# A change to a kernel

A Trainium2 kernel in raw Bass. Each change is traced through the code before it is run; then its result is given, and at the end why.

## The inputs

From the reference program:

~~~python
D_MODEL = 2048
BATCH = 1
SEQ = 512
DEPTH = 1
P_DIM = 256
CONV_CH = 1024
CONV_WIDTH = 31
ATTN_HEADS = 8
ATTN_HEAD_DIM = 64
ATTN_V_DIM = 2 * ATTN_HEAD_DIM
Q_BLOCK = 128
N_BRANCHES = 2
PEER_HEADS = 8
PEER_N_KEYS = 128
PEER_N_EXPERTS = PEER_N_KEYS * PEER_N_KEYS
PEER_KEY_DIM = 256
PEER_HALF = PEER_KEY_DIM // 2
PEER_TOPK = 16
TOKEN_BLOCK = 128
LN_EPS = 1e-5
ALPHA = (2.0 * DEPTH) ** 0.25
BETA = (8.0 * DEPTH) ** -0.25
COL_CONV = 2 * CONV_CH
COL_Q = ATTN_HEADS * 2 * ATTN_HEAD_DIM
COL_K = ATTN_HEADS * 2 * ATTN_HEAD_DIM
COL_V = ATTN_HEADS * ATTN_V_DIM
COL_GATE = N_BRANCHES * D_MODEL
IN_COLS = COL_CONV + COL_Q + COL_K + COL_V + COL_GATE
SPLITS = (COL_CONV, COL_CONV + COL_Q, COL_CONV + COL_Q + COL_K, COL_CONV + COL_Q + COL_K + COL_V)
kernel_name = "hybrid_conv_diffattn_peer_deepnorm"
~~~

The reference program's inputs, by name, type and shape:

~~~text
x: float32 [1, 512, 2048]
p: float32 [1, 1, 512, 256]
w_in: float32 [1, 2048, 9216]
b_gate: float32 [1, 4096]
conv_dw_w: float32 [1, 31, 1, 1024]
conv_dw_b: float32 [1, 1024]
conv_ln_g: float32 [1, 1024]
conv_ln_b: float32 [1, 1024]
conv_w_out: float32 [1, 1024, 2048]
attn_lambda_q1: float32 [1, 64]
attn_lambda_k1: float32 [1, 64]
attn_lambda_q2: float32 [1, 64]
attn_lambda_k2: float32 [1, 64]
attn_subln_g: float32 [1, 128]
attn_w_o: float32 [1, 1024, 2048]
w_out: float32 [1, 2048, 2048]
ln1_g: float32 [1, 2048]
ln1_b: float32 [1, 2048]
peer_w_q: float32 [1, 2048, 2048]
peer_sub_keys: float32 [1, 8, 2, 128, 128]
peer_u: float32 [1, 16384, 2048]
peer_v: float32 [1, 16384, 2048]
ln2_g: float32 [1, 2048]
ln2_b: float32 [1, 2048]
ple_w_proj: float32 [1, 256, 2048]
ple_w_gate: float32 [1, 2048, 2048]
ple_b_gate: float32 [1, 2048]
~~~

## The kernel

This version passes the check below. Parts that the changes do not touch are left out, as marked.

~~~python
from contextlib import ExitStack
import concourse.bass as bass
from concourse import mybir
P = 128
F32 = mybir.dt.float32
F32R = mybir.dt.float32r
U32 = mybir.dt.uint32
ALU = mybir.AluOpType
ACT = mybir.ActivationFunctionType
AX = mybir.AxisListType
D = 2048
T = 512
TT = T // P
KD = D // P
CH = 1024
NH = 8
W = 31
NK = 128
TOPK = 16
PH = 8
ALPHA = 2.0 ** 0.25
LAM0 = 0.2
EPS = 1e-5
# ... lines 24 to 38 left out
B6 = B5 + 2 * U5
B7 = B6 + 2 * U6
B8 = B7 + 2 * U7
NB = B8 + 2 * U8
NU = NB // 2
AHEAD = 4
FIRST_GATE_TAIL = 3 * NH
TD = T - P
NX = 32
TU = TD - NX
NJ = P // NX
NP = PH * TOPK
NRT = 6
PRE = 10
POST = PRE + 8 * NRT
RING = 4
NXP = NP // NJ
NUP = NXP + NP
NTG = 24
TILE_DOTS = [j % 4 != 3 for j in range(32)]
POST_DOTS = [j % 5 != 4 and j < 20 for j in range(4 * (64 - POST))]
assert sum(TILE_DOTS) == NTG and NTG * NRT + sum(POST_DOTS) == NUP and NTG % RING == 0
assert NTG < NXP <= 2 * NTG
EARLY = [(NUP - 60) * j // (2 * NP) for j in range(2 * NP)]
LATE = [NUP - 60 + 50 * j // NP for j in range(NP)]
LEAD = 2
DVE_LO = B5 + 4 * PRE
C_BIAS, C_LNG, C_LNB, C_SLOPE, NCPAR = W, W + 1, W + 2, W + 3, W + 5
V_LN1G, V_LN1B, V_LN2G, V_LN2B, V_PLEB, V_BG, V_SUB = 0, 16, 32, 48, 64, 80, 112
NPV = 113
def build(nc, ws, xT, pT, cpar, pvec, lamT, keysT, u_tab, v_tab, out):
    out2 = out.rearrange("b t d -> (b t) d")
    gate_sp = nc.dram_tensor("gate_spill", (2 * KD, P, T), F32).ap()
    eg_sp = nc.dram_tensor("expert_spill", (NK, P, 2, TD), F32).ap()
    eg_flat = eg_sp.rearrange("k p c (t o) -> (k p c t) o", o=1)
    with ExitStack() as ctx:
        def sem(name):
            return ctx.enter_context(nc.semaphore(name))
        KB = 1024
        base = 16512
        size = 212832 - 64
        ctx.enter_context(nc.sbuf_tensor("arena", [P, size // 4], F32))
        def at(name, offset, shape, dt=F32):
            n = 4
            for s in shape[1:]:
                n *= s
            assert offset + n <= size, (name, offset + n, size)
            return nc.alloc_sbuf_tensor_at(name, shape, dt, offset=base + offset)
# ... lines 87 to 98 left out
        urows = at("urows", o_s, [P, RING, D])
        vrows = at("vrows", o_alo, [P, RING, D])
# ... lines 101 to 105 left out
        yacc = at("yacc", o_s + 24 * KB, [P, D])
# ... lines 107 to 110 left out
        def small(name, shape, dt=F32):
            n = 4
            for s in shape[1:]:
                n *= s
            t = at(name, c[0], shape, dt)
            c[0] += (n + 31) // 32 * 32
            return t
# ... lines 118 to 184 left out
        best = small("best", [P, TT, PH, TOPK])
        bpos = small("bpos", [P, TT, PH, TOPK], U32)
        k1f = small("k1f", [P, TT, PH, TOPK])
        k2f = small("k2f", [P, TT, PH, TOPK])
        cand2 = small("cand2", [P, TT, TOPK * TOPK])
        bnow = small("bnow", [P, TT, TOPK])
        pnow = small("pnow", [P, TT, TOPK], U32)
        pab = small("pab", [P, 2, TT, TOPK], U32)
        pabf = small("pabf", [P, 2, TT, TOPK])
        know = small("know", [P, 2, TT, TOPK])
        hot = small("hot", [P, TT, TOPK, TOPK])
        pick = small("pick", [P, TT, TOPK])
        i1n = small("i1n", [P, TT, PH, TOPK])
        i2n = small("i2n", [P, TT, PH, TOPK])
        gn = small("gn", [P, TT, PH, TOPK])
        gsum = small("gsum", [P, TT * PH])
        grcp = small("grcp", [P, TT * PH])
        assert c[0] <= o_c
        c[0] = o_phase
        gd = small("gd", [P, NP])
        idf = small("idf", [P, NP])
        idx = small("idx", [P, NP], U32)
        hd = small("hd", [P, NP])
        idxs = small("idxs", [P, RING, 8], U32)
        xg = small("xg", [P, 2, NXP])
        hx = small("hx", [P, NXP])
        goff = small("goff", [P, TD // P, NP], U32)
        gval = small("gval", [P, TD // P, NP])
        o_route = c[0]
        gflat = small("gflat", [P, TD // P, NP])
        gone = small("gone", [P, TD // P, NP])
        same = small("same", [P, NP])
        xsrc = small("xsrc", [P, 2, NP])
        c[0] = o_route
        hg = small("hg", [P, 2, 2, 2, TD])
        wt = small("wt", [P, TD])
        o_route_end = c[0]
        c[0] = max(c[0], o_after_ln + 8 * KB)
        hst = small("hst", [P, 2, TD])
        msum2 = at("msum2", c[0] - 3 * KB, [P, T])
        o_p = c[0]
        assert c[0] <= size
        c[0] = o_p
        pin = small("pin", [P, 2, T])
        assert c[0] <= size
        c[0] = o_after_ln
        sig = small("sig", [P, 2, T])
        yT = small("yT", [P, 2, T])
        yn = small("yn", [P, 2, TT, P])
        assert c[0] <= size
        ps = [ctx.enter_context(nc.psum_tensor(f"bank{i}", [P, T], F32)) for i in range(4)]
        quad = ctx.enter_context(nc.psum_tensor("quad", [P, D], F32))
# ... lines 237 to 241 left out
        blk_done = sem("blk_done")
# ... lines 243 to 279 left out
        zero_out = sem("zero_out")
        soft_in = sem("soft_in")
        soft_exp = sem("soft_exp")
        offs_ok = sem("offs_ok")
        sum_ok = sem("sum_ok")
        put = [sem(f"put{a}") for a in range(TD // P)]
        evac5 = sem("evac5")
        gelu_out = [sem("gelu_out0"), sem("gelu_out1")]
        hg_in = [sem(f"hg_in{i}") for i in range(2)]
        x1t_full = sem("x1t_full")
        x1e_full = sem("x1e_full")
        x1e_ok = sem("x1e_ok")
        xsrc_ok = sem("xsrc_ok")
        xg_in = sem("xg_in")
        hx_ok = sem("hx_ok")
        hx_gelu = sem("hx_gelu")
        hx_w = sem("hx_w")
        xw_in = sem("xw_in")
        idx_ok = sem("idx_ok")
        rows_in = [sem(f"rows_in{i}") for i in range(RING)]
        dots_ok = sem("dots_ok")
        hd_gelu = sem("hd_gelu")
        yacc_ok = sem("yacc_ok")
        yacc_full = sem("yacc_full")
        yacc_used = sem("yacc_used")
        w_ok = sem("w_ok")
        evac6 = sem("evac6")
        p_in = sem("p_in")
        p_ok = sem("p_ok")
        evac7 = sem("evac7")
        evac8 = sem("evac8")
        y_ok = sem("y_ok")
        yT_full = sem("yT_full")
        yn_ok = sem("yn_ok")
        out_done = [sem("out_done0"), sem("out_done1")]
        block = ctx.enter_context(nc.Block())
        @block.sync
        def _(sp):
            def load_unit(u, s):
                nxt = sp.snap(u + 2)
                sp.wait_ge(lo_done, 2 * u + 2)
                sp.dma_start(raw[:, s], ws[nxt]).then_inc(raw_in[s], 16)
# ... lines 322 to 338 left out
            def load_gates(j, s):
                j = sp.snap(j)
                sp.dma_start(gl[:, s, 0], gate_sp[j]).then_inc(gl_in[s], 16)
                sp.dma_start(gl[:, s, 1], gate_sp[j + KD]).then_inc(gl_in[s], 16)
# ... lines 343 to 355 left out
            def load_x(j, s):
                j = sp.snap(j)
                sp.dma_start(xr[:, s], xT[:, j]).then_inc(xr_in[s], 16)
# ... lines 359 to 370 left out
            def expert_loads(first, n):
                with sp.Fori(0, n) as i:
                    for s in range(2):
                        load_unit(2 * i + first + (B4 // 2 + s), s)
            def load_hg(k, s):
                k2 = sp.snap(k * 2)
                sp.dma_start(hg[:, s], eg_sp[bass.ds(k2, 2)].rearrange("k p c t -> p k c t")
                             ).then_inc(hg_in[s], 16)
            expert_loads(0, U4 // 2 + POST)
            for k in range(2 * (64 - POST)):
# ... lines 381 to 383 left out
                if k == 6:
                    for a in range(TD // P):
                        sp.wait_ge(put[a], 16 * NP)
                    for s in range(2):
                        sp.wait_ge(gelu_out[s], 16 * 4)
                    for s in range(2):
                        load_hg(s, s)
                if k in (9, 10):
                    sp.wait_ge(w_ok, 2 * (k - 7) - 2)
                    load_hg(k - 7, k - 9)
            def group_loads(g, first=False, hg_pairs=4):
                for k in range(8):
                    if first and k in (0, 2):
                        for s in range(2):
                            sp.wait_ge(gelu_out[s], 16 * (6 if k == 0 else U5 // 2))
                    if first and k == 0:
                        for pair in range(2):
# ... lines 401 to 418 left out
        def _(pool):
# ... lines 420 to 433 left out
            nc.gpsimd.affine_select(out=nd[:], in_=nd[:], compare_op=ALU.is_ge, fill=-1e30,
                                    base=T - P, pattern=[[-1, T]], channel_multiplier=1)
            pool.drain().then_inc(const_ok, 1)
            def lo_part(b, s):
                pool.wait_ge(hi_done, b + 1)
                nc.gpsimd.tensor_tensor(wlo[:, s], raw[:, s // 2, s % 2], whi[:, s].bitcast(F32),
                                        ALU.subtract).then_inc(lo_done, 1)
            def lo_parts(first, n):
                with pool.Fori(0, n // 4) as i:
                    for s in range(4):
                        lo_part(4 * i + (first + s), s)
            def spread_picks():
                pool.wait_ge(xsrc_ok, 1)
                for j in range(NJ):
                    pool.dma_start(xg[j * NX:(j + 1) * NX], xsrc[P - NX:P, :, j * NXP:(j + 1) * NXP]
                                   ).then_inc(xg_in, 16)
            def put_gate(a, n):
                if n == 0:
                    pool.wait_ge(offs_ok, 1)
                    pool.wait_ge(zero_out, 16 * NK // 4)
                pool.wait_ge(sum_ok, (n // TOPK * 2 + a) * TOPK + n % TOPK + 1 if a < 2 else 2 * NP + n + 1)
                if n % TOPK == 0 and n:
                    pool.wait_ge(put[a], 16 * n)
                nc.gpsimd.indirect_dma_start(
                    eg_flat, bass.IndirectOffsetOnAxis(ap=goff[:, a, n:n + 1], axis=0),
                    gval[:, a, n:n + 1], None).then_inc(put[a], 16)
            def extra_gates():
                pool.wait_ge(hx_w, 1)
                for j in range(NJ):
                    pool.dma_start(gone[P - NX:P, TU // P, j * NXP:(j + 1) * NXP],
                                   hx[j * NX:(j + 1) * NX]).then_inc(xw_in, 16)
            def put_gates(n):
                for j, at_row in enumerate(EARLY):
                    if at_row == n:
                        put_gate(j // TOPK % 2, j // (2 * TOPK) * TOPK + j % TOPK)
                if n == NTG * 3 + 2:
                    extra_gates()
                for j, at_row in enumerate(LATE):
                    if at_row == n:
                        put_gate(TU // P, j)
            def gather_rows(first, n_rows, table, rows, gates=False):
                for n in range(n_rows):
                    s = n % RING
                    pool.wait_ge(idx_ok, first + n + 1)
                    nc.gpsimd.indirect_dma_start(
                        rows[:, s], None, table,
                        bass.IndirectOffsetOnAxis(ap=idxs[:, s, 0:1], axis=0)).then_inc(rows_in[s], 16)
                    if gates:
                        put_gates(n)
            lo_parts(0, DVE_LO)
            spread_picks()
            gather_rows(0, NUP, u_tab, urows, gates=True)
            gather_rows(NUP, NP, v_tab, vrows)
            pool.wait_ge(lo_done, B7)
            lo_parts(B7, NB - B7)
        @block.tensor
        def _(pe):
            def three(ps_out, hi, lo, xh, xl, first, last):
                pe.matmul(ps_out, hi, xh, start=first, stop=False)
                pe.matmul(ps_out, hi, xl, start=False, stop=False)
                return pe.matmul(ps_out, lo, xh, start=False, stop=last)
            def one_block(b, s, bank, half, wait_x=None, n=T):
                pe.wait_ge(lo_done, b + 1)
                for k in range(8):
                    kk = 8 * half + k
                    if wait_x is not None:
                        pe.wait_ge(wait_x, kk + 1)
                    t = slice(k * P, (k + 1) * P)
                    mm = three(ps[bank][:, 0:n], whi[:, s, t], wlo[:, s, t], ahi[:, kk, 0:n],
                               alo[:, kk, 0:n], kk == 0, kk == KD - 1)
                mm.then_inc(blk_done, 1)
            def norm_mean(i, total):
                pe.wait_ge(ln[i]["sum"], 1)
                pe.matmul(ps_x[:], ones[:], total[:], start=True, stop=True).then_inc(ln[i]["mean"], 1)
            def first_units(b, wait_x):
                for half in range(2):
                    pe.wait_ge(lo_done, b + half + 3)
                    for k in range(8):
                        pe.wait_ge(wait_x, 8 * half + k + 1)
                        t, kk = slice(k * P, (k + 1) * P), 8 * half + k
                        for u in range(2):
                            mm = three(ps[u][:], whi[:, 2 * u + half, t], wlo[:, 2 * u + half, t],
                                       ahi[:, kk], alo[:, kk], kk == 0, kk == KD - 1)
                            if k == 7 and u == 0:
                                mm.then_inc(blk_done, 1)
                mm.then_inc(blk_done, 2)
            def norm_var(i, n):
                for k in range(n):
                    pe.wait_ge(ln[i]["sqr"], k + 1)
                    mm = pe.matmul(ps_o[:], ones[:], sq[:, k % 2], start=(k == 0), stop=(k == n - 1))
                    mm.then_inc(ln[i]["sqr_used"], 1)
            pe.wait_ge(const_ok, 1)
            pe.wait_ge(lam_prod, 1)
            pe.matmul(ps_x[:, 0:2], ones[0:64, :], lamp[:], start=True, stop=True).then_inc(lam_sum, 1)
            def scores(h, b):
                if b == 0:
                    pe.wait_ge(evac1, 8 * h + 4)
                else:
                    pe.wait_ge(s_free, 4 * h + b)
                for m in range(2):
                    r = slice(64 * m, 64 * m + 64)
                    mm = pe.matmul(ps_s[m][:, 0:(b + 1) * P], qT[r, b * P:(b + 1) * P],
                                   kT[r, 0:(b + 1) * P], start=True, stop=True)
                mm.then_inc(s_full, 1)
            def turn_v(h):
                pe.wait_ge(evac1, 8 * h + 5)
                for k in range(TT):
                    mm = pe.transpose(ps_o[:, k * P:(k + 1) * P], vT[:, k * P:(k + 1) * P], ident[:])
                mm.then_inc(vtr_full, 1)
            def turn_a(h, b):
                pe.wait_ge(a_ok, 4 * h + b + 1)
                if b >= 2:
                    pe.wait_ge(aT_ok, 4 * h + b - 1)
                for k in range(b + 1):
                    mm = pe.transpose(ps_t[b % 2][:, k * P:(k + 1) * P], aN[:, k * P:(k + 1) * P], ident[:])
                mm.then_inc(t_full, 1)
            def weigh_v(h, b):
                if b == 0:
                    pe.wait_ge(vn_ok, h + 1)
                pe.wait_ge(aT_ok, 4 * h + b + 1)
                for k in range(b + 1):
                    mm = pe.matmul(ps_o[:, b * P:(b + 1) * P], aT[:, b % 2, k * P:(k + 1) * P],
                                   vn[:, k], start=(k == 0), stop=(k == b))
                if b == TT - 1:
                    mm.then_inc(o_full, 1)
            def turn_o(h):
                pe.wait_ge(on_ok, h + 1)
                for k in range(TT):
                    mm = pe.transpose(ps_x[:, k * P:(k + 1) * P], on[:, k * P:(k + 1) * P], ident[:])
                mm.then_inc(oT_full, 1)
            pe.wait_ge(setup_ok, 1)
            def head(h, first=False):
                for n in range(16):
                    if n % 2 == 0:
                        pe.wait_ge(evac1, 8 * h + n // 2 + 1)
                    one_block(16 * h + n, n % 4, n // 2 % 2, n % 2,
                              wait_x=x_pair if first and n < 2 else None)
                    if n == 4:
                        scores(h, 0)
# ... lines 573 to 597 left out
            for n in range(2 * U1T):
# ... lines 599 to 606 left out
                if n == 7:
                    norm_var(0, NH)
            def branch_unit(j, s, wait_x=False):
                for half, (xh, xl) in enumerate(((swhi, swlo), (oThi, oTlo))):
                    pe.wait_ge(lo_done, 2 * j + (B2 + half + 1))
                    for k in range(8):
                        if wait_x and half == 0:
                            pe.wait_ge(ln[0]["lo_ok"], k + 1)
                        t = slice(k * P, (k + 1) * P)
                        w = 2 * s + half
                        mm = three(ps[w][:], whi[:, w, t], wlo[:, w, t], xh[:, k], xl[:, k], k == 0, k == 7)
                    mm.then_inc(blk_done, 1)
            pe.wait_ge(evac1, 2 + U1 + U1T)
            pe.wait_ge(oT_lo, NH)
            for s in range(2):
                branch_unit(s, s, wait_x=(s == 0))
            with pe.Fori(1, U2 // 2) as i:
                for s in range(2):
                    pe.wait_ge(evac2, 2 * i + s - 1)
                    branch_unit(2 * i + s, s)
            def out_unit(j, s, first=False):
                if not first:
                    pe.wait_ge(res_ok, j - 1)
                for half in range(2):
                    one_block(2 * j + (B3 + half), 2 * s + half, s, half,
                              wait_x=mix_ok if first and s == 0 else None)
            pe.wait_ge(evac2, U2)
            out_unit(0, 0, first=True)
# ... lines 635 to 640 left out
            def key_scores(hc, s):
                pe.wait_ge(evac4, hc + 1)
                for a in range(TT):
                    mm = pe.matmul(ps_s[s][:, a * P:(a + 1) * P], qs[:, s, a * P:(a + 1) * P],
                                   keys[:, hc], start=True, stop=True)
                mm.then_inc(sc_full, 1)
            def query_pair(i, second=False):
                for s in range(2):
                    for half in range(2):
                        one_block(4 * i + (B4 + 2 * s + half), 2 * s + half, s, half)
                        if second and s == 0 and half == 0:
                            pe.wait_ge(sc_free, 1)
                            key_scores(0, 0)
                        if half == 0:
                            pe.wait_ge(sc_free, 2 * i + s)
                            key_scores(2 * i + (s - 1), 1 - s)
# ... lines 657 to 663 left out
            def expert_step(i):
                for s in range(2):
                    pe.wait_ge(evac5, i * 2 + (s + 1))
                    for half in range(2):
                        one_block(i * 4 + (B5 + 2 * s + half), 2 * s + half, s, half, n=TU)
# ... lines 669 to 683 left out
            def value_group(g, q):
                for u in range(8):
                    pe.wait_ge(evac6, g * 8 + (u + 1))
                    for half in range(2):
                        b, s = g * 16 + (B6 + 2 * u + half), 2 * (u % 2) + half
                        pe.wait_ge(lo_done, b + 1)
                        for k in range(8):
# ... lines 691 to 693 left out
                            mm = three(ps[s][:, 0:TD], whi[:, s, t], wlo[:, s, t],
                                       xwhi[q][:, k], xwlo[q][:, k], k == 0, k == 7)
                        mm.then_inc(blk_done, 1)
            pe.wait_ge(evac5, 2 + U5)
            with pe.Fori(0, 8) as i:
                for q in range(2):
                    value_group(2 * i + q, q)
            def project(n, first_bank, after=None):
                pe.wait_ge(lo_done, B7 + n + 1)
                for j in range(4):
                    if n == 1:
                        pe.wait_ge(yacc_used, j + 1)
                    for k in range(2):
                        t = slice((2 * j + k) * P, (2 * j + k + 1) * P)
                        mm = three(ps[first_bank + j][:], whi[:, n, t], wlo[:, n, t],
                                   phi[:, k], plo[:, k], k == 0, k == 1)
                    if j == 1 and after is not None:
                        after()
                mm.then_inc(blk_done, 1)
            def mean_of_x2():
                pe.wait_ge(evac7, 8)
                norm_mean(2, msum2)
# ... lines 716 to 730 left out
            def turn_y(m, s):
                pe.wait_ge(y_ok, m + 1)
                pe.wait_ge(yn_ok, m + 1)
                for a in range(TT):
                    mm = pe.transpose(ps_t[s][:, a * P:(a + 1) * P], yT[:, s, a * P:(a + 1) * P], ident[:])
                mm.then_inc(yT_full, 1)
            def ple_pair(i, second=False):
                for s in range(2):
                    pe.wait_ge(evac8, 2 * i + (s - 1))
                    for half in range(2):
                        one_block(4 * i + (B8 + 2 * s + half), 2 * s + half, s, half)
                        if second and s == 0:
                            turn_y(half, half)
                        elif half == 0:
                            turn_y(2 * i + (s - 1), 1 - s)
# ... lines 746 to 752 left out
        def _(act):
            def hi_part(b, s, unit=None):
                nxt = b + AHEAD
                act.wait_ge(blk_done, b + 1)
                act.wait_ge(raw_in[s // 2], unit)
                act.activation(whi[:, s], raw[:, s // 2, s % 2], ACT.Copy).then_inc(hi_done, 1)
            def step(b, s):
                hi_part(b, s, (b - s) * 4 + 32)
            def norm_squares(i, n, src):
                for k in range(n):
                    act.wait_ge(ln[i]["cent"], k + 1)
                    if k >= 2:
                        act.wait_ge(ln[i]["sqr_used"], k - 1)
                    act.activation(sq[:, k % 2], src[:, k], ACT.Square).then_inc(ln[i]["sqr"], 1)
                act.wait_ge(ln[i]["sqr_used"], n)
                act.activation(std[:], ps_o[:], ACT.Sqrt, bias=eps[:], scale=1.0 / (n * P)
                               ).then_inc(ln[i]["std_ok"], 1)
            def norm_affine(i, n, dst, hi, func, gain, bias, between=None):
                for k in range(n):
                    if between is not None:
                        between(k)
                    act.wait_ge(ln[i]["scaled"], k + 1)
                    act.activation(dst[:, k], nrm[:, k % 2], func, bias=bias(k), scale=gain(k)
                                   ).then_inc(ln[i]["affine"], 1)
                    act.drain()
                    act.activation(hi[:, k], dst[:, k], ACT.Copy).then_inc(ln[i]["hi_ok"], 1)
# ... lines 779 to 792 left out
            def softmax_exp(h, b):
                act.wait_ge(max_ok, 4 * h + b + 1)
                n = (b + 1) * P
                for m in range(2):
                    e = act.activation(sc[:, m, 0:n], sc[:, m, 0:n], ACT.Exp, bias=nmx[:, m:m + 1],
                                       accum_out=sums[:, m:m + 1])
                act.drain().then_inc(exp_ok, 1)
            def take_aT(h, b):
                act.wait_ge(t_full, 4 * h + b + 1)
                n = (b + 1) * P
                act.copy(aT[:, b % 2, 0:n], ps_t[b % 2][:, 0:n]).then_inc(aT_ok, 1)
            def take_gate(g, bank, slot):
                act.activation(gout[:, slot], ps[bank][:], ACT.Sigmoid, bias=pv[:, bass.ds(g + V_BG, 1)]
                               ).then_inc(evac1, 1)
                act.drain()
                act.dma_start(gate_sp[g], gout[:, slot]).then_inc(gate_out[slot], 16)
            def take_o(h):
                act.wait_ge(oT_full, h + 1)
                act.activation(oTf[:], ps_x[:], ACT.Copy, scale=sub8[:])
                act.drain()
                act.activation(oThi[:, h], oTf[:], ACT.Copy).then_inc(oT_hi, 1)
            def head(h, first=False):
                for n in range(16):
                    step(16 * h + n, n % 4)
# ... lines 817 to 886 left out
            with act.Fori(0, PH) as i:
                for s in range(4):
                    step(4 * i + (B4 + s), s)
                    if s % 2 == 1:
                        act.copy(qs[:, s // 2], ps[s // 2][:]).then_inc(evac4, 1)
            def expert_step(i, first=False):
                for s in range(4):
                    step(i * 4 + (B5 + s), s)
                    if s % 2 == 1:
                        u = s // 2
                        if not first:
                            act.wait_ge(gelu_out[u], i * 16)
                        else:
                            act.activation(hst[:, u, TU:TD], ones[:, 0:NX], ACT.Copy)
                        act.activation(hst[:, u, 0:TU], ps[u][:, 0:TU], ACT.Gelu_apprx_tanh).then_inc(evac5, 1)
                        act.drain()
                        act.dma_start(eg_sp[i * 2 + u, :, 0], hst[:, u]).then_inc(gelu_out[u], 16)
            act.copy(x1e[:, :, TD:T].rearrange("p k (j t) -> p k j t", j=NJ),
                     res[:, :, TU:TD].unsqueeze(2).broadcast_to((P, KD, NJ, NX))).then_inc(x1e_ok, 1)
            expert_step(0, first=True)
            act.wait_ge(x1e_full, 1)
# ... lines 908 to 914 left out
            act.wait_ge(hx_ok, 1)
            act.activation(hx[:], hx[:], ACT.Gelu_apprx_tanh).then_inc(hx_gelu, 1)
            with act.Fori(PRE + 16, 64) as i:
                expert_step(i)
            act.wait_ge(dots_ok, 1)
            act.activation(hd[:], hd[:], ACT.Gelu_apprx_tanh).then_inc(hd_gelu, 1)
            with act.Fori(0, U6 // 2) as i:
                for s in range(4):
                    step(4 * i + (B6 + s), s)
            def take_e(n, first_bank):
                for j in range(4):
                    act.copy(eT[:, 4 * n + j], ps[first_bank + j][:]).then_inc(evac7, 1)
# ... lines 927 to 933 left out
            take_e(3, 2)
            def take_y(m, s, first=False):
                act.wait_ge(yT_full, m + 1)
                if not first:
                    act.wait_ge(out_done[s], (m - s) * 8)
                act.copy(yn[:, s].rearrange("p a b -> p (a b)"), ps_t[s][:]).then_inc(yn_ok, 1)
                act.drain()
                act.dma_start(out2.rearrange("(a p) (j d) -> j p a d", p=P, d=P)[m], yn[:, s]
                              ).then_inc(out_done[s], 16)
            def ple_pair(i, first=False, last=False):
                for s in range(4):
                    b = 4 * i + (B8 + s)
                    if last:
                        act.wait_ge(blk_done, b + 1)
                    else:
                        step(b, s)
# ... lines 950 to 952 left out
                    if s % 2 == 1:
                        u = s // 2
                        act.activation(sig[:, u], ps[u][:], ACT.Sigmoid,
                                       bias=pv[:, bass.ds(2 * i + (V_PLEB + u), 1)]).then_inc(evac8, 1)
            ple_pair(0, first=True)
            with act.Fori(1, U8 // 2 - 1) as i:
# ... lines 959 to 962 left out
        def _(dve):
# ... lines 964 to 979 left out
            def attention_weights(h, b):
# ... lines 981 to 987 left out
                dve.drain()
                dve.tensor_reduce(nmx[:], sc[:, :, 0:n], AX.X, ALU.max, negate=True).then_inc(max_ok, 1)
                dve.wait_ge(exp_ok, 4 * h + b + 1)
                dve.reciprocal(rcp[:], sums[:])
# ... lines 992 to 998 left out
                dve.scalar_tensor_tensor(aN[:, 0:n], sc[:, 0, 0:n], rcp[:, 0:1], sc[:, 1, 0:n],
                                         ALU.mult, ALU.add).then_inc(a_ok, 1)
            def o_low(h):
                dve.wait_ge(oT_hi, h + 1)
                dve.tensor_tensor(oTlo[:, h], oTf[:], oThi[:, h].bitcast(F32), ALU.subtract
                                  ).then_inc(oT_lo, 1)
            def head(h, first=False):
                dve.drain()
                dve.tensor_copy(cur[:], par[:, h])
# ... lines 1008 to 1037 left out
            o_low(NH - 1)
            def norm(i, n, src, after):
                dve.drain().then_inc(ln[i]["sum"], 1)
                dve.wait_ge(ln[i]["mean"], 1)
                for k in range(n):
                    dve.scalar_tensor_tensor(src[:, k], ps_x[:], -1.0 / (n * P), src[:, k],
                                             ALU.mult, ALU.add).then_inc(ln[i]["cent"], 1)
                dve.wait_ge(ln[i]["std_ok"], 1)
                dve.reciprocal(rstd[:], std[:])
# ... lines 1047 to 1056 left out
            def after_conv(k):
                dve.tensor_tensor(swlo[:, k], conv[:, k], swhi[:, k].bitcast(F32), ALU.subtract
                                  ).then_inc(ln[0]["lo_ok"], 1)
            norm(0, NH, conv, after_conv)
            dve.wait_ge(zero_out, 16 * NK // 4)
            with dve.Fori(0, U2 // 2) as i:
                for s in range(2):
                    dve.wait_ge(gl_in[s], 32 * i + 32)
                    dve.wait_ge(blk_done, 4 * i + (B2 + 2 * s + 2))
                    dve.tensor_tensor(gl[:, s, 0], gl[:, s, 0], ps[2 * s][:], ALU.mult)
                    dve.tensor_tensor(gl[:, s, 1], gl[:, s, 1], ps[2 * s + 1][:], ALU.mult).then_inc(evac2, 1)
# ... lines 1068 to 1072 left out
                    dve.tensor_tensor(alo[:, 2 * i + s], mt[:], ahi[:, 2 * i + s].bitcast(F32),
                                      ALU.subtract).then_inc(mix_ok, 1)
            def residual_pair(i, first=False):
                for s in range(2):
                    dve.wait_ge(xr_in[s], 16 * i + 16)
                    dve.wait_ge(blk_done, 4 * i + (B3 + 2 * s + 2))
                    dve.scalar_tensor_tensor(res[:, 2 * i + s], xr[:, s], ALPHA, ps[s][:],
                                             ALU.mult, ALU.add).then_inc(res_ok, 1)
                    dve.drain()
                    if first and s == 0:
                        dve.tensor_copy(msum[:], res[:, 0])
                    else:
                        dve.tensor_tensor(msum[:], msum[:], res[:, 2 * i + s], ALU.add)
# ... lines 1086 to 1088 left out
            def after_ln1(k):
                dve.tensor_tensor(alo[:, k], res[:, k], ahi[:, k].bitcast(F32), ALU.subtract
                                  ).then_inc(ln[1]["lo_ok"], 1)
            norm(1, KD, res, after_ln1)
            def best16(vals, idx, a, b):
                for t in range(TT):
                    dve.max(vals[:, t, 0:8], a[:, t])
# ... lines 1096 to 1159 left out
            dve.tensor_copy(idx[:], idf[:])
            dve.tensor_copy(gd[:], gn[:, last].rearrange("p h k -> p (h k)"))
            dve.drain()
            mine = TU // P
            assert TU % P == P - NX
            dve.scalar_tensor_tensor(idf[:], i1n[:, mine].rearrange("p h k -> p (h k)"), float(NK),
                                     i2n[:, mine].rearrange("p h k -> p (h k)"), ALU.mult, ALU.add)
            dve.tensor_copy(xsrc[:, 1], gn[:, mine].rearrange("p h k -> p (h k)"))
            dve.drain()
            dve.tensor_copy(xsrc[:, 0].bitcast(U32), idf[:])
            dve.drain().then_inc(xsrc_ok, 1)
            dense = slice(0, TD // P)
            dve.scalar_tensor_tensor(gflat[:].rearrange("p a n -> p (a n)"),
                                     i2n[:, dense].rearrange("p a h k -> p (a h k)"), float(NK),
                                     i1n[:, dense].rearrange("p a h k -> p (a h k)"), ALU.mult, ALU.add)
            dve.tensor_copy(gone[:].rearrange("p a n -> p (a n)"),
                            gn[:, dense].rearrange("p a h k -> p (a h k)"))
            dve.drain()
            for a in range(TD // P):
                dve.tensor_scalar(gflat[:, a], gflat[:, a], 2.0 * TD, gcol[:, a:a + 1], ALU.mult, ALU.add)
            dve.drain()
            dve.tensor_copy(goff[:].rearrange("p a n -> p (a n)"), gflat[:].rearrange("p a n -> p (a n)"))
            dve.drain().then_inc(offs_ok, 1)
            def lo_part(b, s):
                dve.wait_ge(hi_done, b + 1)
                dve.tensor_tensor(wlo[:, s], raw[:, s // 2, s % 2], whi[:, s].bitcast(F32),
                                  ALU.subtract).then_inc(lo_done, 1)
            def name_rows(n, s, extra=False):
                src = xg[:, 0, n:n + 1].bitcast(U32) if extra else idx[:, bass.ds(n, 1)]
                dve.tensor_copy(idxs[:, s, 0:1], src).then_inc(idx_ok, 1)
            def dot(n, m, s, more=True):
                dve.wait_ge(rows_in[s], 16 * m + 16)
                dve.scalar_tensor_tensor(urows[:, s], urows[:, s], 1.0, quad[:], ALU.mult, ALU.mult,
                                         accum_out=hd[:, bass.ds(n, 1)])
                dve.drain()
                if more:
                    name_rows(n + RING, s)
            def extra_dot(n):
                dve.wait_ge(rows_in[n % RING], 16 * (n // RING) + 16)
                rows = urows[:, n % RING].rearrange("p (k d) -> p k d", k=KD)
                dve.scalar_tensor_tensor(rows, rows, 1.0, x1e[:, :, TD:T], ALU.mult, ALU.mult,
                                         accum_out=hx[:, n:n + 1])
                dve.drain()
                if n + RING < NXP:
                    name_rows(n + RING, n % RING, extra=True)
                else:
                    name_rows(n + RING - NXP, n % RING)
                if n == NXP - 1:
                    dve.drain().then_inc(hx_ok, 1)
            def sum_gate(j):
                if j < 2 * NP:
                    a, n = j // TOPK % 2, j // (2 * TOPK) * TOPK + j % TOPK
                else:
                    a, n = TU // P, j - 2 * NP
                if j == 2 * NP:
                    dve.wait_ge(xw_in, 16 * NJ)
                dve.scalar_tensor_tensor(same[:], gflat[:, a], gflat[:, a, n:n + 1], gone[:, a], ALU.is_equal,
                                         ALU.mult, accum_out=gval[:, a, n:n + 1])
                dve.drain().then_inc(sum_ok, 1)
            def expert_tile(t, extra=False):
                n = 0
                def next_dot():
                    nonlocal n
                    if extra and NTG * t + n < NXP:
                        extra_dot(NTG * t + n)
                    else:
                        dot(NTG * t + (n - NXP), NTG // RING * t + n // RING, n % RING)
                    n += 1
                for j, with_dot in enumerate(TILE_DOTS):
                    lo_part(32 * t + (DVE_LO + LEAD + j), (j + LEAD) % 4)
                    m = 32 * t + j
                    for i in range(m * 8 // 3, (m + 1) * 8 // 3 if m < 96 else 0):
                        sum_gate(i)
                    for i in range(max(0, m - 112) * 8 // 3, (m - 111) * 8 // 3 if 112 <= m < 160 else 0):
                        sum_gate(2 * NP + i)
                    if with_dot:
                        next_dot()
            dve.wait_ge(xg_in, 16 * NJ)
            for n in range(RING):
                name_rows(n, n, extra=True)
            dve.wait_ge(x1e_ok, 2)
            dve.wait_ge(x1t_full, 1)
            dve.wait_ge(lo_done, DVE_LO)
            for j in range(LEAD):
                lo_part(DVE_LO + j, j)
            expert_tile(0, extra=True)
            expert_tile(1, extra=True)
            expert_tile(2)
            dve.wait_ge(hx_gelu, 1)
            dve.tensor_tensor(hx[:], hx[:], xg[:, 1], ALU.mult).then_inc(hx_w, 1)
            for t in range(3, NRT):
                expert_tile(t)
            n = NTG * NRT
            for j, with_dot in enumerate(POST_DOTS):
                if B5 + 4 * POST + LEAD + j < B6:
                    lo_part(B5 + 4 * POST + LEAD + j, (j + LEAD) % 4)
                if with_dot:
                    dot(n - NXP, n // RING, n % RING, more=n + RING < NUP)
                    n += 1
            dve.drain().then_inc(dots_ok, 1)
            def expert_weights(g, k, q):
                s = k // 2 % 2
                dve.drain()
                dve.wait_ge(hg_in[s], g * 32 + 16 * (k // 4 + 1))
                dve.tensor_tensor(wt[:], hg[:, s, k % 2, 0], hg[:, s, k % 2, 1], ALU.mult)
                dve.drain()
                dve.tensor_copy(xwhi[q][:, k], wt[:])
                dve.drain()
                dve.tensor_tensor(xwlo[q][:, k], wt[:], xwhi[q][:, k].bitcast(F32), ALU.subtract
                                  ).then_inc(w_ok, 1)
            def add_rows(n, m, s, first=False, more=True):
                dve.drain()
                dve.wait_ge(rows_in[s], 16 * m + (16 + 16 * NUP // RING))
                w = hd[:, bass.ds(n, 1)]
                if first:
                    dve.tensor_scalar(yacc[:], vrows[:, s], w, None, ALU.mult)
                else:
                    dve.scalar_tensor_tensor(yacc[:], vrows[:, s], w, yacc[:], ALU.mult, ALU.add)
                dve.drain()
                if more:
                    name_rows(n + RING, s)
            for k in range(8):
                expert_weights(0, k, 0)
                if k >= 5:
                    lo_part(B6 + k - 5, k - 5)
            lo_part(B6 + 3, 3)
            dve.wait_ge(blk_done, B6)
            for n in range(RING):
                name_rows(n, n)
            dve.wait_ge(p_in, 16)
            dve.tensor_copy(phi[:], pin[:])
            dve.drain()
            dve.tensor_tensor(plo[:], pin[:], phi[:].bitcast(F32), ALU.subtract).then_inc(p_ok, 1)
            dve.wait_ge(hd_gelu, 1)
            dve.tensor_tensor(hd[:], hd[:], gd[:], ALU.mult)
            def add_values(g, q, first=False, last=False):
                for u in range(8):
                    ahead = not last or u < 6
                    if not last:
                        if u == 0:
                            expert_weights(g + 1, 0, 1 - q)
                        if u < 7:
                            expert_weights(g + 1, u + 1, 1 - q)
                    if ahead:
                        lo_part(g * 16 + (B6 + 2 * u + 4), 2 * u % 4)
                    dve.wait_ge(blk_done, g * 16 + (B6 + 2 * u + 2))
                    for n in range(2):
                        r = res[:, 2 * u + n, 0:TD]
                        p = ps[2 * (u % 2) + n][:, 0:TD]
                        if first:
                            ad = dve.scalar_tensor_tensor(r, r, ALPHA, p, ALU.mult, ALU.add)
                        else:
                            ad = dve.tensor_tensor(r, r, p, ALU.add)
                    ad.then_inc(evac6, 1)
                    if last:
                        for n in range(2):
                            dve.drain()
                            if u == 0 and n == 0:
                                dve.tensor_copy(msum2[:, 0:TD], res[:, 0, 0:TD])
                            else:
                                dve.tensor_tensor(msum2[:, 0:TD], msum2[:, 0:TD], res[:, 2 * u + n, 0:TD], ALU.add)
                    if first:
                        for n in range(max(0, 2 * (u - 3)), 2 * (u - 2) if 3 <= u < 7 else 0):
                            add_rows(n, n // RING, n % RING, first=(n == 0))
                    else:
                        add_rows(8 * g + u, 2 * g + u // RING, u % RING, more=not (last and u >= RING))
                    if ahead:
                        lo_part(g * 16 + (B6 + 2 * u + 5), (2 * u + 1) % 4)
            add_values(0, 0, first=True)
            add_values(1, 1)
            with dve.Fori(1, 7) as i:
                for q in range(2):
                    add_values(2 * i + q, q)
            add_values(14, 0)
            add_values(15, 1, last=True)
            dve.drain().then_inc(yacc_ok, 1)
            dve.wait_ge(yacc_full, 1)
            for q in range(4):
                r = res[:, 4 * q:4 * q + 4, TD:T]
                ya = dve.scalar_tensor_tensor(r, r, ALPHA, ps[4 + q][:].rearrange("p (k t) -> p k t", k=4),
                                              ALU.mult, ALU.add)
                ya.then_inc(yacc_used, 1)
            dve.drain()
            dve.tensor_reduce(msum2[:, TD:T], res[:, :, TD:T].rearrange("p k t -> p t k"), AX.X, ALU.add)
            def after_ln2(k):
                dve.tensor_tensor(alo[:, k], res[:, k], ahi[:, k].bitcast(F32), ALU.subtract
                                  ).then_inc(ln[2]["lo_ok"], 1)
            norm(2, KD, res, after_ln2)
            with dve.Fori(0, U8 // 2) as i:
                for s in range(2):
                    dve.wait_ge(evac8, 2 * i + s + 1)
                    dve.tensor_tensor(sig[:, s], sig[:, s], eT[:, 2 * i + s], ALU.mult)
                    dve.drain()
                    dve.tensor_tensor(yT[:, s], sig[:, s], res[:, 2 * i + s], ALU.add).then_inc(y_ok, 1)
def kernel(**inputs):
    import numpy as np
# ... lines 1356 to 1358 left out
    def units(w):
        return w.reshape(2, 8, P, -1, P).transpose(3, 2, 0, 1, 4).reshape(-1, P, 2, 1024)
    win = units(a["w_in"][0])
    conv_v, conv_g = win[0:8], win[8:16]
    q, k, v, gates = win[16:24], win[24:32], win[32:40], win[40:72]
# ... lines 1364 to 1374 left out
    def chunks(x):
        return x.reshape(-1, P).T
# ... lines 1377 to 1395 left out
    args = [nc.dram_tensor(n, x.shape, F32, kind="ExternalInput").ap() for n, x in arrays.items()]
    args.append(nc.dram_tensor("y", (1, T, D), F32, kind="ExternalOutput").ap())
# ... lines 1398 to 1401 left out
~~~

## The check

Each version is built for the chip and then run in the instruction-level simulator with its race detector on. The run must end, and the outputs must be finite and agree with the reference within bounds. A version can fail by a data race, a semaphore race, a deadlock, NaN or inf, wrong values, a read of memory that it has not written, or a refusal by the build. The simulator fills memory that was never written with NaN and refuses most reads of bytes that still belong to an earlier tile. The race detector takes semaphore waits and drains, with what follows from them, as order. Queue order serves between TensorE's matmuls and transposes, except in the row-tile case below; on another engine it does not order a compute instruction's write after an earlier compute instruction's read, whatever the distance. It also counts as data races, when nothing orders them, two engines on one PSUM bank and 32-partition quadrant, reads included; two matmuls from different row tiles of one tiling mode into one bank and quadrant; and two Pool instructions in which different Q7 cores both read or both write the same 16 partitions, the cores being counted from each operand's start partition. A wait on an engine's compute instruction covers its earlier compute instructions. Most reads of SBUF or PSUM bytes last written under another tensor's name are refused, padding included.

## Change 1, to the kernel above

~~~diff
--- before.py
+++ after.py
@@ -59,8 +59,9 @@
 POST_DOTS = [j % 5 != 4 and j < 20 for j in range(4 * (64 - POST))]
 assert sum(TILE_DOTS) == NTG and NTG * NRT + sum(POST_DOTS) == NUP and NTG % RING == 0
 assert NTG < NXP <= 2 * NTG
-EARLY = [(NUP - 60) * j // (2 * NP) for j in range(2 * NP)]
-LATE = [NUP - 60 + 50 * j // NP for j in range(NP)]
+PUTS = 3 * NP
+PUT_ROW = [6 + 154 * j // PUTS for j in range(PUTS)]
+SUM_BLOCKS = 204
 LEAD = 2
 DVE_LO = B5 + 4 * PRE
 C_BIAS, C_LNG, C_LNB, C_SLOPE, NCPAR = W, W + 1, W + 2, W + 3, W + 5
@@ -205,7 +206,6 @@
         idf = small("idf", [P, NP])
         idx = small("idx", [P, NP], U32)
         hd = small("hd", [P, NP])
-        idxs = small("idxs", [P, RING, 8], U32)
         xg = small("xg", [P, 2, NXP])
         hx = small("hx", [P, NXP])
         goff = small("goff", [P, TD // P, NP], U32)
@@ -213,7 +213,7 @@
         o_route = c[0]
         gflat = small("gflat", [P, TD // P, NP])
         gone = small("gone", [P, TD // P, NP])
-        same = small("same", [P, NP])
+        same = small("same", [P, 2, NP])
         xsrc = small("xsrc", [P, 2, NP])
         c[0] = o_route
         hg = small("hg", [P, 2, 2, 2, TD])
@@ -295,7 +295,7 @@
         hx_gelu = sem("hx_gelu")
         hx_w = sem("hx_w")
         xw_in = sem("xw_in")
-        idx_ok = sem("idx_ok")
+        rows_used = sem("rows_used")
         rows_in = [sem(f"rows_in{i}") for i in range(RING)]
         dots_ok = sem("dots_ok")
         hd_gelu = sem("hd_gelu")
@@ -463,27 +463,37 @@
                     pool.dma_start(gone[P - NX:P, TU // P, j * NXP:(j + 1) * NXP],
                                    hx[j * NX:(j + 1) * NX]).then_inc(xw_in, 16)
             def put_gates(n):
-                for j, at_row in enumerate(EARLY):
-                    if at_row == n:
-                        put_gate(j // TOPK % 2, j // (2 * TOPK) * TOPK + j % TOPK)
-                if n == NTG * 3 + 2:
+                if n == 3 * NTG + RING:
                     extra_gates()
-                for j, at_row in enumerate(LATE):
-                    if at_row == n:
-                        put_gate(TU // P, j)
-            def gather_rows(first, n_rows, table, rows, gates=False):
-                for n in range(n_rows):
-                    s = n % RING
-                    pool.wait_ge(idx_ok, first + n + 1)
+                for j in range(PUTS):
+                    if PUT_ROW[j] == n:
+                        if j < 2 * NP:
+                            put_gate(j // TOPK % 2, j // (2 * TOPK) * TOPK + j % TOPK)
+                        else:
+                            put_gate(TU // P, j - 2 * NP)
+            def gather_u():
+                for n in range(NUP):
+                    if n >= RING:
+                        pool.wait_ge(rows_used, n - RING + 1)
+                    at_col = xg[:, 0, n:n + 1].bitcast(U32) if n < NXP else idx[:, n - NXP:n - NXP + 1]
                     nc.gpsimd.indirect_dma_start(
-                        rows[:, s], None, table,
-                        bass.IndirectOffsetOnAxis(ap=idxs[:, s, 0:1], axis=0)).then_inc(rows_in[s], 16)
-                    if gates:
-                        put_gates(n)
+                        urows[:, n % RING], None, u_tab,
+                        bass.IndirectOffsetOnAxis(ap=at_col, axis=0)).then_inc(rows_in[n % RING], 16)
+                    put_gates(n)
+            def gather_v():
+                pool.wait_ge(blk_done, B6)
+                for n in range(NP):
+                    if n >= RING:
+                        pool.wait_ge(rows_used, NUP + n - RING + 1)
+                    nc.gpsimd.indirect_dma_start(
+                        vrows[:, n % RING], None, v_tab,
+                        bass.IndirectOffsetOnAxis(ap=idx[:, n:n + 1], axis=0)).then_inc(rows_in[n % RING], 16)
             lo_parts(0, DVE_LO)
             spread_picks()
-            gather_rows(0, NUP, u_tab, urows, gates=True)
-            gather_rows(NUP, NP, v_tab, vrows)
+            pool.wait_ge(offs_ok, 1)
+            pool.wait_ge(xg_in, 16 * NJ)
+            gather_u()
+            gather_v()
             pool.wait_ge(lo_done, B7)
             lo_parts(B7, NB - B7)
         @block.tensor
@@ -1180,30 +1190,20 @@
             dve.drain()
             dve.tensor_copy(goff[:].rearrange("p a n -> p (a n)"), gflat[:].rearrange("p a n -> p (a n)"))
             dve.drain().then_inc(offs_ok, 1)
+            dve.wait_ge(xg_in, 16 * NJ)
             def lo_part(b, s):
                 dve.wait_ge(hi_done, b + 1)
                 dve.tensor_tensor(wlo[:, s], raw[:, s // 2, s % 2], whi[:, s].bitcast(F32),
                                   ALU.subtract).then_inc(lo_done, 1)
-            def name_rows(n, s, extra=False):
-                src = xg[:, 0, n:n + 1].bitcast(U32) if extra else idx[:, bass.ds(n, 1)]
-                dve.tensor_copy(idxs[:, s, 0:1], src).then_inc(idx_ok, 1)
-            def dot(n, m, s, more=True):
+            def dot(n, m, s):
                 dve.wait_ge(rows_in[s], 16 * m + 16)
                 dve.scalar_tensor_tensor(urows[:, s], urows[:, s], 1.0, quad[:], ALU.mult, ALU.mult,
-                                         accum_out=hd[:, bass.ds(n, 1)])
-                dve.drain()
-                if more:
-                    name_rows(n + RING, s)
+                                         accum_out=hd[:, bass.ds(n, 1)]).then_inc(rows_used, 1)
             def extra_dot(n):
                 dve.wait_ge(rows_in[n % RING], 16 * (n // RING) + 16)
                 rows = urows[:, n % RING].rearrange("p (k d) -> p k d", k=KD)
                 dve.scalar_tensor_tensor(rows, rows, 1.0, x1e[:, :, TD:T], ALU.mult, ALU.mult,
-                                         accum_out=hx[:, n:n + 1])
-                dve.drain()
-                if n + RING < NXP:
-                    name_rows(n + RING, n % RING, extra=True)
-                else:
-                    name_rows(n + RING - NXP, n % RING)
+                                         accum_out=hx[:, n:n + 1]).then_inc(rows_used, 1)
                 if n == NXP - 1:
                     dve.drain().then_inc(hx_ok, 1)
             def sum_gate(j):
@@ -1213,9 +1213,14 @@
                     a, n = TU // P, j - 2 * NP
                 if j == 2 * NP:
                     dve.wait_ge(xw_in, 16 * NJ)
-                dve.scalar_tensor_tensor(same[:], gflat[:, a], gflat[:, a, n:n + 1], gone[:, a], ALU.is_equal,
-                                         ALU.mult, accum_out=gval[:, a, n:n + 1])
-                dve.drain().then_inc(sum_ok, 1)
+                here = slice(0, n // TOPK * TOPK + TOPK)
+                dve.scalar_tensor_tensor(same[:, j % 2, here], gflat[:, a, here], gflat[:, a, n:n + 1], gone[:, a, here],
+                                         ALU.is_equal, ALU.mult, accum_out=gval[:, a, n:n + 1]
+                                         ).then_inc(sum_ok, 1)
+            def sum_gates(block):
+                dve.drain()
+                for j in range(PUTS * block // SUM_BLOCKS, min(PUTS, PUTS * (block + 1) // SUM_BLOCKS)):
+                    sum_gate(j)
             def expert_tile(t, extra=False):
                 n = 0
                 def next_dot():
@@ -1227,16 +1232,9 @@
                     n += 1
                 for j, with_dot in enumerate(TILE_DOTS):
                     lo_part(32 * t + (DVE_LO + LEAD + j), (j + LEAD) % 4)
-                    m = 32 * t + j
-                    for i in range(m * 8 // 3, (m + 1) * 8 // 3 if m < 96 else 0):
-                        sum_gate(i)
-                    for i in range(max(0, m - 112) * 8 // 3, (m - 111) * 8 // 3 if 112 <= m < 160 else 0):
-                        sum_gate(2 * NP + i)
+                    sum_gates(32 * t + j)
                     if with_dot:
                         next_dot()
-            dve.wait_ge(xg_in, 16 * NJ)
-            for n in range(RING):
-                name_rows(n, n, extra=True)
             dve.wait_ge(x1e_ok, 2)
             dve.wait_ge(x1t_full, 1)
             dve.wait_ge(lo_done, DVE_LO)
@@ -1253,8 +1251,9 @@
             for j, with_dot in enumerate(POST_DOTS):
                 if B5 + 4 * POST + LEAD + j < B6:
                     lo_part(B5 + 4 * POST + LEAD + j, (j + LEAD) % 4)
+                sum_gates(32 * NRT + j)
                 if with_dot:
-                    dot(n - NXP, n // RING, n % RING, more=n + RING < NUP)
+                    dot(n - NXP, n // RING, n % RING)
                     n += 1
             dve.drain().then_inc(dots_ok, 1)
             def expert_weights(g, k, q):
@@ -1267,25 +1266,21 @@
                 dve.drain()
                 dve.tensor_tensor(xwlo[q][:, k], wt[:], xwhi[q][:, k].bitcast(F32), ALU.subtract
                                   ).then_inc(w_ok, 1)
-            def add_rows(n, m, s, first=False, more=True):
+            def add_rows(n, m, s, first=False):
                 dve.drain()
                 dve.wait_ge(rows_in[s], 16 * m + (16 + 16 * NUP // RING))
                 w = hd[:, bass.ds(n, 1)]
                 if first:
-                    dve.tensor_scalar(yacc[:], vrows[:, s], w, None, ALU.mult)
+                    dve.tensor_scalar(yacc[:], vrows[:, s], w, None, ALU.mult).then_inc(rows_used, 1)
                 else:
-                    dve.scalar_tensor_tensor(yacc[:], vrows[:, s], w, yacc[:], ALU.mult, ALU.add)
-                dve.drain()
-                if more:
-                    name_rows(n + RING, s)
+                    dve.scalar_tensor_tensor(yacc[:], vrows[:, s], w, yacc[:], ALU.mult, ALU.add
+                                             ).then_inc(rows_used, 1)
             for k in range(8):
                 expert_weights(0, k, 0)
                 if k >= 5:
                     lo_part(B6 + k - 5, k - 5)
             lo_part(B6 + 3, 3)
             dve.wait_ge(blk_done, B6)
-            for n in range(RING):
-                name_rows(n, n)
             dve.wait_ge(p_in, 16)
             dve.tensor_copy(phi[:], pin[:])
             dve.drain()
@@ -1322,7 +1317,7 @@
                         for n in range(max(0, 2 * (u - 3)), 2 * (u - 2) if 3 <= u < 7 else 0):
                             add_rows(n, n // RING, n % RING, first=(n == 0))
                     else:
-                        add_rows(8 * g + u, 2 * g + u // RING, u % RING, more=not (last and u >= RING))
+                        add_rows(8 * g + u, 2 * g + u // RING, u % RING)
                     if ahead:
                         lo_part(g * 16 + (B6 + 2 * u + 5), (2 * u + 1) % 4)
             add_values(0, 0, first=True)
~~~

### Trace

1. The diff, in order.
 - Constants: `EARLY`/`LATE` become `PUTS` = 384, `PUT_ROW` and `SUM_BLOCKS` = 204.
 - SBUF: `idxs` goes; `same` becomes [P, 2, NP].
 - Semaphores: `idx_ok` goes; `rows_used` comes.
 - Pool: puts follow `PUT_ROW`; `extra_gates` moves to row 76; `gather_u` and `gather_v` take offsets from `xg` and `idx`, and wait on `rows_used`, `offs_ok`, `xg_in` and `blk_done`.
 - DVE: `name_rows` goes; dots and `add_rows` increment `rows_used`; drains after them go.
 - DVE: `sum_gate` works on a prefix `here`, increments on the instruction itself, and is spread by `sum_gates(block)`.

2. Sizes. NX=32, NJ=4, NXP=32, NP=128, NUP=160, POST=58. `POST_DOTS` has 24 entries, 16 true (j below 20, not 4, 9, 14, 19). Dots: 24*6+16 = 160. `idxs` frees 128 bytes. `same` grows by 512 bytes in the overlay after `o_route`: gflat 1536 + gone 1536 + same 1024 + xsrc 1024 = 5120 bytes, under `hg`'s 12288. The cursor is reset to `o_route` afterwards, so the final total does not grow.

3. Coverage of sums and puts. Block 0 gives range(0, 1); block 1 gives 1 to 2; block 203 ends at 384; blocks 204 to 215 are empty. `PUT_ROW[0]` = 6 and `PUT_ROW[383]` = 6+153 = 159, the last row of `gather_u`. Every put is issued. The value waited on is j+1 for both kinds of put, which is the order of `sum_gate`.

4. Is `same` rewritten without order? A block holds at most two sums (384/204 = 1.88), with opposite j%2. `sum_gates` starts with a drain, so sum j+2 is always behind one. `gval` columns differ. The pair is clean.

5. Does `sum_ok` cover `gval`? The drain is gone and the increment sits on the instruction with `accum_out`. The Trainium skill ("PSUM — Partial Sum Buffer") says an engine-attached update fires on completion. The accumulator write is an output of that builder call; the VectorE page describes such an op as two instructions, main and accumulator read. Which of them carries the increment is not printed, so a small doubt stays. The dots do not share it: `rows_used` only protects `urows`, while `hd` and `hx` are published through drains.

6. Is a prefix sum right? `here` covers heads 0 up to the head of n. Within one head the 16 picks are distinct pairs. An expert picked in heads 1 and 5 gets a partial sum from head 1 and the full one from head 5. The result needs head 5's put to land last: `if n % TOPK == 0 and n: pool.wait_ge(put[a], 16 * n)` makes all earlier heads of that tile land first. At n=80 it waits 1280, exactly 80 puts. The final value equals the old full sum. For a=2 the extra tokens' weights are in `gone` before sum 256, through `xw_in` 64.

7. First gathers. Pool waits `offs_ok` (a DVE drain after `idx`) and `xg_in` 64, so both offset tensors are written. The [P,1] column offset has the same form as `goff[:, a, n:n + 1]`; the bitcast keeps 4 bytes. Old users of `urows`' bytes: the old first `idx_ok` came from DVE right after the same `xg_in` wait, so the new waits carry the same order.

8. Ring reuse. Gather 4 waits `rows_used` 1, dot 0; gather 159 waits 156, dot 155. `gather_v` n=4 waits 161, `add_rows` 0; n=127 waits 284, `add_rows` 123. Counts fit. `rows_in` per slot: 40 u rows give 640, and the v wait is 16*m+16+640. `vrows` starts after `blk_done` B6, when PE's expert reads of `alo` are over. The DVE accesses of `urows` slot 3 precede `yacc`'s first write by the drain in `add_rows`.

9. Could Pool and DVE wait on each other? Put j follows gather r = 6+0.401j; the DVE has passed about 0.398j dots when sum j is done, so at most row r-6 or so is needed by then. Start: put 0 at row 6 needs sum 0 in block 0, and gather 6 needs dots 0 to 2. Middle: sum 256 is in block 136, after 102 dots, and waits `xw_in`; Pool issues that at row 76, which needs dot 72 and `hx_w`, set before tile 3. Puts before row 76 have j below about 175, summed by block 93. End: sum 383 is in block 203, POST j=11; put 383 at row 159 needs dot 155. No cycle here.

10. The SP queue is tighter. At k == 6 it waits `put[a]` 16*128, formerly finished at row 149, now at 159. Dot 155 is the twelfth post dot, at j=13 (0-3, 5-8, 10-13). Before it comes `lo_part` of block B5+4*POST+15, unit offset 7. `load_unit(u)` fetches u+2; `expert_loads` ends at u offset -1. Lines 381 to 383 are left out; if each k loads one unit, as the counts imply, k=5 fetches offset 7, before k=6. Its wait is `lo_done` offset 12, already reachable. ACT's conversion of offset 15 happens at step 11, which needs only earlier blocks. So dot 155 is reached, put 159's row drains and SP goes on. It fits by a single unit.

11. The overlay on `gone`, `gflat` and `same`: `load_hg` follows all puts, and put 383 follows `sum_ok` 384, which covers earlier DVE sums. `extra_gates` writes `gone` tile 2 only; DVE reads that tile after `xw_in`. Ordered.

12. Removed drains. After a dot comes `lo_part` (writes `wlo`, guarded by `hi_done`) or `sum_gates` with its own drain. After `add_rows` comes `lo_part`, another `add_rows` with a leading drain, or, at the end of the last group, the add into `res` (which touches neither `yacc` nor `vrows`) and then the `yacc_ok` drain. `yacc`'s read-after-write is always behind a drain. In the last group `res` is summed into `msum2` behind its own drains. `yacc_ok` is a drain.

13. Semaphore races: `rows_used` is raised by DVE alone, in order; `blk_done` by PE alone. No wait can be met by mixed increments.

14. Weighing. No certain fault appears. The riskiest access is SP's all-puts wait at k=6, closed by the unit loaded at k=5; next is `gval` behind the undrained `sum_ok`, closed by `.then_inc(sum_ok, 1)` on the summing instruction. The forecast is a pass.

Verdict before the run: it passes the check (chance of passing: 84 in 100).

### Result

The version passed the check. It also gave the right result on a Trainium2 chip.

## Why change 1 passed

A near version failed with a data race:

~~~text
RaceCondition: Single-core race (core 0)
WRITE(same_149) without proper synchronization with prior op WRITE(same_149) which is DVE instruction #1386, but this WRITE is only synchronized with DVE instructions through #1382.
[cut]
~~~

From that version to this one:

~~~diff
--- before.py
+++ after.py
@@ -214,5 +214,5 @@
         gflat = small("gflat", [P, TD // P, NP])
         gone = small("gone", [P, TD // P, NP])
-        same = small("same", [P, NP])
+        same = small("same", [P, 2, NP])
         xsrc = small("xsrc", [P, 2, NP])
         c[0] = o_route
@@ -464,8 +464,8 @@
                                    hx[j * NX:(j + 1) * NX]).then_inc(xw_in, 16)
             def put_gates(n):
+                if n == 3 * NTG + RING:
+                    extra_gates()
                 for j in range(PUTS):
                     if PUT_ROW[j] == n:
-                        if j == 2 * NP:
-                            extra_gates()
                         if j < 2 * NP:
                             put_gate(j // TOPK % 2, j // (2 * TOPK) * TOPK + j % TOPK)
@@ -1215,8 +1215,9 @@
                     dve.wait_ge(xw_in, 16 * NJ)
                 here = slice(0, n // TOPK * TOPK + TOPK)
-                dve.scalar_tensor_tensor(same[:, here], gflat[:, a, here], gflat[:, a, n:n + 1], gone[:, a, here],
+                dve.scalar_tensor_tensor(same[:, j % 2, here], gflat[:, a, here], gflat[:, a, n:n + 1], gone[:, a, here],
                                          ALU.is_equal, ALU.mult, accum_out=gval[:, a, n:n + 1]
                                          ).then_inc(sum_ok, 1)
             def sum_gates(block):
+                dve.drain()
                 for j in range(PUTS * block // SUM_BLOCKS, min(PUTS, PUTS * (block + 1) // SUM_BLOCKS)):
                     sum_gate(j)
~~~

The easiest place to break is the scratch `same`. The passing kernel put `dve.drain().then_inc(sum_ok, 1)` after every sum; the change moves the increment onto the summing instruction and drops that drain. Nothing reads `same`, but every sum writes it. Under the checker's rules as stated, order comes from waits and drains, and the message counts the second of two DVE writes as a race.

Two lines keep it right together. `dve.drain()` at the head of `sum_gates` orders each block behind the earlier ones. `same[:, j % 2, here]` separates the sums inside a block, of which 384/204 allows at most two.

The near version had one `same` and no such drain. Its message names two writes of `same_149`, the later one synchronized only through #1382 while the prior is #1386; likely two consecutive sums.

The near diff also moves `extra_gates()`. In the near version it stood at put 256, on row `6 + 154 * 256 // 384` = 108, after a gather that waits for `rows_used` 105. DVE stops at sum 256, in block 136, with 102 dots done, waiting for `xw_in`. That would deadlock (not run). At row 76 the gather needs only 73, and `hx_w` is raised once 72 dots are done.

The trace in hindsight. The forecast was right. Step 4 decided it, with the block drain and the two slots; step 9 closed the `extra_gates` cycle. Step 3's "block 1 gives 1 to 2" holds only if both ends are counted: 384*2//204 is 3, so block 1 is range(1, 3), sums 1 and 2; the coverage stands. Step 10 rested on left-out lines, for the unit loaded at each k; the pass shows that no deadlock arises there. Step 5's doubt, whether `sum_ok` covers the accumulator output `gval`, is not tested by the pass: the `rows_used` wait ahead of each put already needs a dot that comes after its sum on DVE, and a wait on that dot covers the earlier sum; the chip's right result agrees in the run made.

To carry over. When a per-instruction drain is removed from a repeated VectorE op, check its throwaway output as well as its result: count how many writes fall between two remaining drains and compare with the number of scratch slots.
